# A change to a kernel

A Trainium2 kernel in Tile for eight cores. Each change is traced through the code before it is run; then its result is given, and at the end why.

## The inputs

From the reference program:

~~~python
D_MODEL = 1024
BATCH = 1
SEQ = 256
DEPTH = 2
N_A_LAYERS = DEPTH // 2
N_B_LAYERS = DEPTH - N_A_LAYERS
N_DENSE = (DEPTH + 1) // 2
N_MOE = DEPTH // 2
DN_HEADS = 8
DN_DK = 128
DN_DV = 128
DN_CONV = 4
DN_CHUNK = 64
SW_Q_HEADS = 16
SW_KV_HEADS = 4
SW_HEAD_DIM = 64
SW_WINDOW = 128
SW_BLOCK = 128
D_FF = 2816
N_EXPERTS = 8
TOP_K = 2
D_EXPERT = 2816
DEEP_ALPHA = (2 * DEPTH) ** 0.25
DEEP_BETA = (8 * DEPTH) ** -0.25
LN_EPS = 1e-5
RMS_EPS = 1e-6
kernel_name = "yoco_deltanet_swa_sink_alibi_moe_deepnorm"
_drawn_inputs = setup_float32
def setup_float32(seed: int = 0) -> dict:
    key = jax.random.key(0)
    ks = jax.random.split(key, 20)
    f32 = jnp.float32
    D = D_MODEL
    def nrm(k, shape, scale):
        return jax.random.normal(k, shape, f32) * scale
    dn_in_width = 2 * DN_HEADS * DN_DK + 2 * DN_HEADS * DN_DV + 2 * DN_HEADS
    dt = jnp.exp(jax.random.uniform(ks[3], (N_A_LAYERS, DN_HEADS), f32,
                                    math_log(1e-3), math_log(1e-1)))
    dt_bias = dt + jnp.log(-jnp.expm1(-dt))
    n_kv = SW_KV_HEADS * SW_HEAD_DIM
    w_k = nrm(ks[7], (D, n_kv), D ** -0.5)
    w_v = nrm(ks[8], (D, n_kv), D ** -0.5 * DEEP_BETA)
    return {
        "x": jax.random.normal(ks[0], (BATCH, SEQ, D), f32),
        "dn_w_in": nrm(ks[1], (N_A_LAYERS, D, dn_in_width), D ** -0.5),
        "dn_conv_w": nrm(ks[2], (N_A_LAYERS, DN_CONV, 2 * DN_HEADS * DN_DK + DN_HEADS * DN_DV), DN_CONV ** -0.5),
        "dn_a_log": jnp.log(jax.random.uniform(ks[4], (N_A_LAYERS, DN_HEADS), f32, 1.0, 16.0)),
        "dn_dt_bias": dt_bias,
        "dn_norm_w": 1.0 + nrm(ks[5], (N_A_LAYERS, DN_DV), 0.02),
        "dn_w_out": nrm(ks[6], (N_A_LAYERS, DN_HEADS * DN_DV, D), (DN_HEADS * DN_DV) ** -0.5 * DEEP_BETA),
        "w_kv_shared": jnp.concatenate([w_k, w_v], axis=1),
        "sw_w_q": nrm(ks[9], (N_B_LAYERS, D, SW_Q_HEADS * SW_HEAD_DIM), D ** -0.5),
        "sw_sinks": nrm(ks[10], (N_B_LAYERS, SW_Q_HEADS), 1.0),
        "sw_w_out": nrm(ks[11], (N_B_LAYERS, SW_Q_HEADS * SW_HEAD_DIM, D), (SW_Q_HEADS * SW_HEAD_DIM) ** -0.5 * DEEP_BETA),
        "ffn_w_gu": nrm(ks[12], (N_DENSE, D, 2 * D_FF), D ** -0.5),
        "ffn_w_down": nrm(ks[13], (N_DENSE, D_FF, D), D_FF ** -0.5 * DEEP_BETA),
        "moe_w_router": nrm(ks[14], (N_MOE, D, N_EXPERTS), D ** -0.5),
        "moe_w_gu": nrm(ks[15], (N_MOE, N_EXPERTS, D, 2 * D_EXPERT), D ** -0.5),
        "moe_w_down": nrm(ks[16], (N_MOE, N_EXPERTS, D_EXPERT, D), D_EXPERT ** -0.5 * DEEP_BETA),
        "ln_g": 1.0 + nrm(ks[17], (DEPTH, 2, D), 0.02),
        "ln_b": nrm(ks[18], (DEPTH, 2, D), 0.02),
    }
def setup_float32(seed=0):
    import zlib
    import numpy as np
    out = dict(_drawn_inputs(seed))
    spreads = {}
    factors = {'dn_norm_w': 8.0, 'sw_sinks': 4.658}
    for name, (base, spread) in spreads.items():
        noise = np.random.default_rng([zlib.crc32(name.encode()), seed]).standard_normal(out[name].shape)
        drawn = base * np.exp(spread * noise) if base else spread * noise
        out[name] = __import__('jax').numpy.asarray(drawn.astype(out[name].dtype))
    for name, factor in factors.items():
        out[name] = (out[name] * factor).astype(out[name].dtype)
    return out
def setup_inputs():
    return {k: jnp.asarray(v).astype(jnp.bfloat16) for k, v in setup_float32(0).items()}
~~~

## The kernel

This version passes the check below. Parts that the changes do not touch are left out, as marked.

~~~python
import math
import concourse.bass as bass
from concourse import mybir
BF = mybir.dt.bfloat16
F32 = mybir.dt.float32
AF = mybir.ActivationFunctionType
OP = mybir.AluOpType
AX = mybir.AxisListType
A8 = ("core_a", "core_b", "hbm")
G8 = [list(range(8))]
ALPHA = 4.0 ** 0.25
CAP = 96
NEG = -1.0e30
BUDGET = 720000
WIDE = 2000000
HEAT_AG = 30
HEAT_A2A = 12
def input_shard_spec():
    return {
        "dn_a_log": (None, A8),
        "dn_dt_bias": (None, A8),
        "sw_w_q": (None, None, A8),
        "sw_sinks": (None, A8),
        "ffn_w_down": (None, A8, None),
        "moe_w_gu": (None, A8, None, None),
        "moe_w_down": (None, A8, None, None),
    }
def dump(nc, name, ap):
    pass
def kernel(tc, ins, outs):
    nc = tc.nc
    pid = nc.partition_id()
    with tc.sbuf_pool(name="sb", bufs=1) as sb, tc.sbuf_pool(name="ov", bufs=1) as ov, tc.psum_pool(name="psum", bufs=7) as pp, tc.psum_pool(name="hot", bufs=1) as hp:
        build(tc, nc, pid, ins, outs, sb, ov, pp, hp)
def build(tc, nc, pid, ins, outs, sb, ov, pp, hotp):
    strict = [True]
    class Eng:
        def __init__(self, e):
            self.e = e
        def __getattr__(self, n):
            f = getattr(self.e, n)
            def call(*a, **k):
                r = f(*a, **k)
                if strict[0]:
                    tc.keep_in_program_order(r)
                return r
            return call
    V, S, T, P = Eng(nc.vector), Eng(nc.scalar), Eng(nc.tensor), Eng(nc.gpsimd)
    def ps(shape, dt=F32):
        return pp.tile(shape, dt, tag="ps", name="ps")
    def st(shape, dt, name):
        return sb.tile(shape, dt, name=name, tag=name)
    cur = [None, None]
    def open_phase(name):
        if cur[0] is not None:
            cur[0].__exit__(None, None, None)
        cur[0] = tc.sbuf_pool(name=name, bufs=1, reuse_waits="tile")
        cur[1] = cur[0].__enter__()
    def tt(shape, dt, name, bufs=1):
        return cur[1].tile(shape, dt, name=name, tag=name, bufs=bufs)
    open_phase("dn")
    def exchange(pairs, kind):
        with tc.collective(replica_groups=G8, shared_outs=[o for o, _ in pairs], sems=len(pairs)) as cc:
            incs = []
            for r, (o, i) in zip(cc.sems, pairs):
                if kind == "ag":
                    incs.append(cc.remote_dma_broadcast_einops(o, i, remote_sem=r, repeat="R p f -> S p R f"))
                else:
                    incs.append(cc.remote_dma_broadcast_einops(o, i, remote_sem=r, rearrange="R p S f -> S p R f"))
            for r, (o, _), inc in zip(cc.sems, pairs, incs):
                cc.wait_inc(r, inc, acquire=[o])
    def ot(shape, name, off):
        return ov.tile(shape, BF, name=name, tag=name, offset=off)
# ... lines 74 to 79 left out
    wq = st([128, 8, 128], BF, "wq")
    wkk = st([128, 8, 2, 64], BF, "wkk")
    wv = st([128, 8, 64], BF, "wv")
    wr = st([128, 8, 9], BF, "wr")
    rows = st([65, 128], BF, "rows")
    crow = st([4, 3, 128], BF, "crow")
    adt = st([128, 2], BF, "adt")
    snk = st([128, 2], BF, "snk")
    xA = [st([128, 8, 4, 32], BF, f"xA{h}") for h in range(2)]
    xB = [st([128, 8, 4, 32], BF, f"xB{h}") for h in range(2)]
    LNEXP, SILU = "natural_log_exp_and_others", "silu_and_others"
    S.preload_act_table_set(LNEXP)
    last = [None]
    def actv(*args, **kw):
        last[0] = S.activation(*args, **kw)
        return last[0]
    def order(b, a, sync=False):
        cls = mybir.DependencyClass.Sync if sync else mybir.DependencyClass.NoSync
        tc.add_manual_dep(b.ins, a.ins.name, mybir.DependencyInfo(cls, mybir.DependencyReason.DATA), reason="order")
    def preload(name):
        order(S.preload_act_table_set(name), last[0])
    dma = nc.sync.dma_start
    window = []
    budget = [WIDE]
    gate = [None]
    def bulk(out, in_):
        d = dma(out=out, in_=in_)
        n = 2
        for v in out.shape:
            n *= v
        j = len(window) - 1
        tot = n
        while j >= 0 and tot + window[j][1] <= budget[0]:
            tot += window[j][1]
            j -= 1
        if j >= 0:
            order(d, window[j][0], True)
        if gate[0] is not None:
            order(d, gate[0], True)
            gate[0] = None
        window.append((d, n))
    w_in = ins["dn_w_in"][0]
    sdma = nc.scalar.dma_start
    dma(out=x_tm[:, 0, :], in_=ins["x"][0][0:128, :])
    sdma(out=crow[:], in_=ins["dn_conv_w"][0].rearrange("w (c n) -> w c n", c=3)[:, :, bass.ds(pid * 128, 128)])
    dma(out=x_tm[:, 1, :], in_=ins["x"][0][128:256, :])
    sdma(out=adt[:, 0:1], in_=ins["dn_a_log"][0:1, :].to_broadcast([128, 1]))
    dma(out=wba[:], in_=w_in[:, 4096:4112].rearrange("(k p) c -> p k c", p=128))
    sdma(out=adt[:, 1:2], in_=ins["dn_dt_bias"][0:1, :].to_broadcast([128, 1]))
    for part in (1, 0, 2, 3):
        dma(out=w4[:, :, part, :], in_=w_in[:, bass.ds(pid * 128 + part * 1024, 128)].rearrange("(k p) c -> p k c", p=128))
    dma(out=rows[0:32, :], in_=ins["ln_g"].rearrange("l j (k p) -> (l j k) p", p=128))
    dma(out=rows[32:64, :], in_=ins["ln_b"].rearrange("l j (k p) -> (l j k) p", p=128))
    dma(out=rows[64:65, :], in_=ins["dn_norm_w"][0:1, :])
    for i in range(8):
# ... lines 135 to 147 left out
    bulk(wr[:, :, 0:8], ins["moe_w_router"][0].rearrange("(k p) c -> p k c", p=128))
    bulk(snk[:], ins["sw_sinks"][0:1, :].to_broadcast([128, 2]))
    wgc = []
    wuc = []
    gsrc = ins["moe_w_gu"][0, 0]
    dsrc = ins["moe_w_down"][0, 0]
    def load_gu(i, pool):
        for lst, base, nm in ((wgc, 0, "mg"), (wuc, 2816, "mu")):
            t = pool.tile([128, 8, 256], BF, name=f"{nm}{i}", tag=f"{nm}{i}")
            for h in range(4):
                bulk(t[:, 2 * h:2 * h + 2, :], gsrc[256 * h:256 * h + 256, base + i * 256:base + (i + 1) * 256].rearrange("(k p) c -> p k c", p=128))
            lst.append(t)
    ones = st([128, 128], BF, "ones")
    ones128 = tt([128, 128], BF, "ones128")
    onesn = st([128, 128], BF, "onesn")
    onesp = st([128, 128], BF, "onesp")
    identf = st([128, 128], F32, "identf")
    identa = st([128, 128], F32, "identa")
    ident = st([128, 128], BF, "ident")
    onesf = st([128, 128], F32, "onesf")
    ustr = st([128, 128], BF, "ustr")
# ... lines 169 to 175 left out
    hot = hotp.tile([128, 512], F32, name="hot", tag="hot")
    def heat(n):
        for _ in range(n):
            T.matmul(hot[:, 0:128], lhsT=ones[:], rhs=ones[:], start=True, stop=True)
    def aff(out, in_, pattern, base, cm, cmp, fill=0.0):
        P.affine_select(out=out, in_=in_, pattern=pattern, compare_op=cmp, fill=fill, base=base, channel_multiplier=cm)
    V.memset(ones[:], 1.0)
    P.memset(onesf[:], 1.0)
    aff(identf[:], onesf[:], [[-1, 128]], 0, 1, OP.is_equal)
    V.memset(zerof[:], 0.0)
    V.memset(one_c[:], 1.0)
# ... lines 187 to 191 left out
    V.memset(onesp[:], 1.0 / 1024)
    V.tensor_copy(ident[:], identf[:])
    mA = tt([128, 128], F32, "mA")
    mL = tt([128, 128], F32, "mL")
    mN = tt([128, 128], F32, "mN")
    mQ = tt([128, 128], F32, "mQ")
    def blk(t):
        return t[:].rearrange("p (j i) -> p j i", i=16)
    pad = tt([128, 3, 259], BF, "pad")
    aff(uincf[:], onesf[:], [[1, 128]], 0, -1, OP.is_ge)
    P.memset(pad[:, :, 0:3], 0.0)
    aff(mA[:], zerof[:], [[1, 128]], 0, -1, OP.is_gt, NEG)
    aff(blk(mA), blk(mA), [[-16, 8], [0, 16]], 0, 1, OP.is_ge, NEG)
    aff(mL[:], zerof[:], [[-1, 128]], 0, 1, OP.is_gt, -NEG)
    aff(blk(mL), blk(mL), [[16, 8], [0, 16]], 15, -1, OP.is_ge, -NEG)
    aff(blk(mN), blk(zerof), [[-16, 8], [0, 16]], -16, 1, OP.is_ge, -NEG)
    aff(mQ[:], zerof[:], [[1, 128]], 0, -1, OP.is_ge, NEG)
    heat(12)
    xT = tt([128, 8, 256], BF, "xT")
    cwc = tt([128, 12], F32, "cwc")
    for a in range(2):
        for h, cp in enumerate((V.tensor_copy, S.copy)):
            pt = ps([128, 4, 128], BF)
            for k in range(4):
                T.transpose(pt[:, k, :], x_tm[:, a, (4 * h + k) * 128:(4 * h + k + 1) * 128], ident[:])
            cp(xT[:, 4 * h:4 * h + 4, a * 128:(a + 1) * 128], pt[:])
        if a == 0:
            pc2 = ps([128, 12], BF)
            for c in range(3):
                T.transpose(pc2[:, 4 * c:4 * c + 4], crow[:, c, :], ident[0:4, 0:4])
            V.tensor_copy(cwc[:], pc2[:])
    cdiag = tt([128, 12, 128], BF, "cdiag")
    def conv_diag(part, eng):
        for i in range(part * 4, part * 4 + 4):
            if eng is S:
                S.mul(cdiag[:, i, :], ident[:], cwc[:, i:i + 1])
            else:
                eng.tensor_scalar(out=cdiag[:, i, :], in0=ident[:], scalar1=cwc[:, i:i + 1], scalar2=None, op0=OP.mult)
    wsel = tt([128, 8, 2], BF, "wsel")
    V.tensor_copy(wsel[:, :, 0:1], wba[:, :, bass.ds(pid, 1)])
    V.tensor_copy(wsel[:, :, 1:2], wba[:, :, bass.ds(pid + 8, 1)])
    conv_diag(0, P)
    conv_diag(2, P)
    P.tensor_scalar(out=identa[:], in0=identf[:], scalar1=ALPHA, scalar2=None, op0=OP.mult)
    aff(ustrf[:], onesf[:], [[1, 128]], 0, -1, OP.is_gt)
    P.tensor_copy(ustr[:], ustrf[:])
    slt = st([128, 16], F32, "slt")
    for h in range(16):
        P.memset(slt[:, h:h + 1], 2.0 ** (-8.0 * (h + 1) / 16))
    dist = st([128, 3, 128], F32, "dist")
    msk = st([128, 3, 128], F32, "msk")
    P.iota(dist[:], pattern=[[0, 3], [-1, 128]], base=0, channel_multiplier=1, allow_small_or_imprecise_dtypes=True)
    P.tensor_scalar(out=dist[:, 1, :], in0=dist[:, 1, :], scalar1=128.0, scalar2=None, op0=OP.add)
    P.memset(msk[:], 0.0)
    for b in (0, 2):
        aff(msk[:, b, :], msk[:, b, :], [[-1, 128]], 0, 1, OP.is_ge, -NEG)
    aff(msk[:, 1, :], msk[:, 1, :], [[1, 128]], 0, -1, OP.is_gt, -NEG)
    iot = st([128, 256], F32, "iot")
    P.iota(iot[:], pattern=[[1, 256]], base=1, channel_multiplier=0, allow_small_or_imprecise_dtypes=True)
    bap = ps([128, 2, 2])
    for a in range(2):
        for k in range(8):
            T.matmul(bap[:, a, :], lhsT=xT[:, k, a * 128:(a + 1) * 128], rhs=wsel[:, k, :], start=(k == 0), stop=(k == 7))
    adtf = tt([128, 2], F32, "adtf")
    ea = tt([128, 1], F32, "ea")
    nea = tt([128, 1], F32, "nea")
    vv = tt([128, 2, 2], F32, "vv")
    sa = tt([128, 2, 2], F32, "sa")
    sp = tt([128, 2, 2], F32, "sp")
    V.tensor_copy(adtf[:], adt[:])
    V.tensor_scalar(out=vv[:, :, 0:1], in0=bap[:, :, 0:1], scalar1=-1.0, scalar2=None, op0=OP.mult)
    V.tensor_scalar(out=vv[:, :, 1:2], in0=bap[:, :, 1:2], scalar1=adtf[:, 1:2], scalar2=None, op0=OP.add)
    V.scalar_tensor_tensor(out=sa[:], in0=vv[:], scalar=-1.0, in1=vv[:], op0=OP.mult, op1=OP.min)
    actv(ea[:], adtf[:, 0:1], AF.Exp)
    actv(sa[:], sa[:], AF.Exp)
    actv(sa[:], sa[:], AF.Ln, bias=one_c[:])
    V.tensor_scalar(out=nea[:], in0=ea[:], scalar1=-1.0, scalar2=None, op0=OP.mult)
    conv_diag(1, V)
    qkvT = tt([128, 3, 256], BF, "qkvT")
    hc = tt([128, 4, 256], F32, "hc")
    sg = tt([128, 4, 256], F32, "sg")
    def proj(part):
        pj = ps([128, 256])
        for k in range(8):
            T.matmul(pj[:], lhsT=w4[:, k, part, :], rhs=xT[:, k, :], start=(k == 0), stop=(k == 7))
        return pj
    def conv(part):
        cv = ps([128, 256])
        for i in range(4):
            T.matmul(cv[:], lhsT=cdiag[:, part * 4 + i, :], rhs=pad[:, part, i:i + 256], start=(i == 0), stop=(i == 3))
        return cv
    def clamp(part, src):
        V.tensor_scalar(out=hc[:, part, :], in0=src[:], scalar1=-80.0, scalar2=None, op0=OP.max)
    def sig_exp(part):
        actv(sg[:, part, :], hc[:, part, :], AF.Exp, scale=-1.0)
    def sig_ln(part):
        actv(sg[:, part, :], sg[:, part, :], AF.Ln, bias=one_c[:])
    def sig_fin(part):
        actv(sg[:, part, :], sg[:, part, :], AF.Exp, scale=-1.0)
    def silu_mul(part, out):
        P.tensor_tensor(out=out, in0=hc[:, part, :], in1=sg[:, part, :], op=OP.mult)
# ... lines 293 to 295 left out
    def l2sum(part):
        ss = ps([128, 256])
        T.matmul(ss[:], lhsT=(ones if part else ones128)[:], rhs=sq[:, part, :], start=True, stop=True)
        return ss
    def l2rs(part, ss):
        actv(rr[:, part, :], ss[:], AF.Ln, bias=(eps_rms if part else eps_q)[:])
        actv(rr[:, part, :], rr[:, part, :], AF.Exp, scale=-0.5)
    g = tt([128, 2], F32, "g")
    beta = tt([128, 2], F32, "beta")
# ... lines 305 to 309 left out
    V.tensor_copy(pad[:, 1, 3:259], pj[:])
    V.scalar_tensor_tensor(out=sp[:], in0=vv[:], scalar=0.0, in1=sa[:], op0=OP.max, op1=OP.add)
    V.tensor_scalar(out=g[:].unsqueeze(2), in0=sp[:, :, 1:2], scalar1=nea[:], scalar2=None, op0=OP.mult)
    actv(beta[:].unsqueeze(2), sp[:, :, 0:1], AF.Exp, scale=-1.0)
    preload(SILU)
    for a in range(2):
        V.tensor_scalar(out=gb[:, a, :], in0=onesf[:], scalar1=g[:, a:a + 1], scalar2=None, op0=OP.mult)
# ... lines 317 to 321 left out
    for a in range(2):
        V.tensor_scalar(out=bdg[:, a, :], in0=ident[:], scalar1=beta[:, a:a + 1], scalar2=None, op0=OP.mult)
    cv = conv(1)
    actv(qkvT[:, 1, :], cv[:], AF.Silu)
    preload(LNEXP)
    for a in range(2):
        T.matmul(gbp[:, a, :], lhsT=gb[:, a, :], rhs=uincf[:], start=True, stop=True)
    T.matmul(gbp[:, 2:4, :].rearrange("p a s -> p (a s)"), lhsT=ones[:], rhs=bdg[:].rearrange("p a s -> p (a s)"), start=True, stop=True)
    V.tensor_tensor(out=sq[:, 1, :], in0=qkvT[:, 1, :], in1=qkvT[:, 1, :], op=OP.mult)
    ss1 = l2sum(1)
    V.tensor_scalar(out=nbeta[:], in0=beta[:], scalar1=-1.0, scalar2=None, op0=OP.mult)
# ... lines 333 to 337 left out
    egr = tt([128, 128], F32, "egr")
    def expo(dst, m):
        for a in range(2):
            V.scalar_tensor_tensor(out=dst[:, a, :], in0=gbp[:, a, :], scalar=gc[:, a:a + 1], in1=m[:], op0=OP.subtract, op1=OP.add)
# ... lines 342 to 348 left out
    V.tensor_tensor(out=qkn[:, 1, :], in0=qkvT[:, 1, :], in1=rr[:, 1, :], op=OP.mult)
    V.scalar_tensor_tensor(out=fA[:], in0=eA[:], scalar=-1.0, in1=gbp[:, 2:4, :], op0=OP.mult, op1=OP.mult)
# ... lines 351 to 361 left out
    RN = []
    for a in range(2):
        p = tt([128, 2, 128], BF, f"pw{a}_0")
        V.tensor_tensor(out=p[:, 0, :], in0=gmk[a][:], in1=fA[:, a, :], op=OP.mult)
        V.scalar_tensor_tensor(out=p[:, 1, :], in0=gmk[a][:], scalar=nbeta[:, a:a + 1], in1=eL[:, a, :], op0=OP.mult, op1=OP.mult)
# ... lines 367 to 369 left out
        P.tensor_tensor(out=y[:], in0=p[:, 0, :], in1=ident[:], op=OP.add)
# ... lines 371 to 511 left out
        V.tensor_tensor(out=t[:], in0=gq[:, a, :], in1=eQ[:, a, :], op=OP.mult)
# ... lines 513 to 517 left out
    WT = tt([128, 128], BF, "WT")
# ... lines 519 to 525 left out
    V.tensor_tensor(out=v1[:], in0=uw[:, 0:128], in1=u1[:], op=OP.subtract)
# ... lines 527 to 539 left out
        V.scalar_tensor_tensor(out=oz[:, a, :], in0=oT[a][:], scalar=lnc[:, 64:65], in1=sg[:, 3, a * 128:(a + 1) * 128], op0=OP.mult, op1=OP.mult)
# ... lines 541 to 544 left out
        V.tensor_tensor(out=ogf[:, a * 128:(a + 1) * 128], in0=oz[:, a, :], in1=orr[:, a, :], op=OP.mult)
# ... lines 546 to 550 left out
    for j in range(2):
        V.scalar_tensor_tensor(out=bias[:, j, :], in0=dist[:].rearrange("p a s -> p (a s)"), scalar=slo[:, j:j + 1], in1=msk[:].rearrange("p a s -> p (a s)"), op0=OP.mult, op1=OP.add)
    snkf = st([128, 2], F32, "snkf")
    V.tensor_scalar(out=snkf[:], in0=snk[:], scalar1=-1.0, scalar2=None, op0=OP.mult)
# ... lines 555 to 561 left out
    def residual_psum(xr):
        rs = []
        for h in range(2):
            r = ps([128, 128])
            T.matmul(r[:], lhsT=identa[:], rhs=xr[:, 4 * h:4 * h + 4, :].rearrange("p k t -> p (k t)"), start=True, stop=False, skip_group_check=True)
            rs.append(r)
        return rs
    def out_proj(rs, w, o):
        for k in range(8):
            for h in range(8):
                T.matmul(rs[k // 4][:, (k % 4) * 32:(k % 4 + 1) * 32], lhsT=w[:, h, k * 128:(k + 1) * 128], rhs=o[:, h, :], start=False, stop=(h == 7), skip_group_check=True)
    def sum_parts(rs, fi):
        for h in range(2):
            for r in range(8):
                T.matmul(rs[h][:], lhsT=ident[:], rhs=fi[h][:, r, :], start=False, stop=(r == 7), skip_group_check=True)
    def layer_norm(rs, idx, name, need_f32=True):
        rb = tt([128, 2, 8, 32], BF, f"rb{name}")
        stp = [ps([128, 32]) for _ in range(2)]
        hs = [slice(0, 4), slice(4, 8)]
        r3 = [r[:].rearrange("p (k t) -> p k t", t=32) for r in rs]
        V.tensor_copy(rb[:, 0, hs[0], :], r3[0])
        actv(rb[:, 1, hs[0], :], r3[0], AF.Square)
        V.tensor_copy(rb[:, 0, hs[1], :], r3[1])
        V.tensor_tensor(out=rb[:, 1, hs[1], :], in0=rb[:, 0, hs[1], :], in1=rb[:, 0, hs[1], :], op=OP.mult)
# ... lines 586 to 588 left out
        for h in range(2):
            for k in range(8):
                T.matmul(rs[h][:].rearrange("p (k t) -> p k t", t=32), lhsT=onesn[:], rhs=rb[:, 0, k, :].unsqueeze(1).to_broadcast([128, 4, 32]), start=False, stop=(k == 7), skip_group_check=True)
        va = tt([128, 32], F32, f"va{name}")
        actv(va[:], stp[0][:], AF.Square)
        V.tensor_tensor(out=va[:], in0=stp[1][:], in1=va[:], op=OP.subtract)
        rs_ = tt([128, 32], F32, f"rs{name}")
        actv(rs_[:], va[:], AF.Ln, bias=eps_ln[:])
        actv(rs_[:], rs_[:], AF.Exp, scale=-0.5)
        rc = tt([128, 8, 32], F32, f"rc{name}")
        rn = tt([128, 8, 32], F32, f"rn{name}")
        yb = [st([128, 4, 32], BF, f"yb{name}{h}") for h in range(2)]
        def col(o, h):
            return lnc[:, o + idx * 8 + 4 * h:o + idx * 8 + 4 * h + 4].unsqueeze(2).to_broadcast([128, 4, 32])
        for h in range(2):
            V.tensor_tensor(out=rc[:, hs[h], :], in0=r3[h], in1=col(0, h), op=OP.mult)
        for h in range(2):
            V.tensor_tensor(out=rn[:, hs[h], :], in0=rc[:, hs[h], :], in1=rs_[:].unsqueeze(1).to_broadcast([128, 4, 32]), op=OP.mult)
        for h in range(2):
            V.tensor_tensor(out=yb[h][:], in0=rn[:, hs[h], :], in1=col(32, h), op=OP.add)
        y = None
        if need_f32:
            y = st([128, 8, 32], F32, f"y{name}")
            for h in range(2):
                V.tensor_tensor(out=y[:, hs[h], :], in0=rn[:, hs[h], :], in1=col(32, h), op=OP.add)
        return y, yb
    def gather_x(xa, yb):
        exchange([(xa[h][:].rearrange("p r k t -> p r (k t)"), yb[h][:].rearrange("p k t -> p (k t)")) for h in range(2)], "ag")
    def xk(xa, k):
        return xa[k // 4][:, :, k % 4, :]
    r1 = residual_psum(xres)
    out_proj(r1, wo1, oga)
    x1, x1b = layer_norm(r1, 0, "a")
    preload(SILU)
    cur[0].__exit__(None, None, None)
    cur[0] = None
    late_cm = tc.sbuf_pool(name="late", bufs=1, reuse_waits="tile")
    late = late_cm.__enter__()
    wo2 = late.tile([128, 8, 1024], BF, name="wo2", tag="wo2")
    for i in range(8):
        for h in range(2):
            bulk(wo2[:, i, 512 * h:512 * h + 512], ins["sw_w_out"][0][128 * i:128 * i + 128, 512 * h:512 * h + 512])
    for i in range(4, 11):
        load_gu(i, sb if i < 8 else late)
    open_phase("mid")
    gather_x(xA, x1b)
    heat(HEAT_AG)
    act = tt([128, 3, 256], BF, "act")
    fs = ((0, 128), (128, 128), (256, 96))
    for i, (f0, fn) in enumerate(fs):
        gu = ps([128, 2, 256])
        for kh in range(2):
            for j in range(2):
                for k in range(4 * kh, 4 * kh + 4):
                    T.matmul(gu[0:fn, j, :], lhsT=fgu[:, k, j * 352 + f0:j * 352 + f0 + fn], rhs=xk(xA, k), start=(k == 0 and j == 0), stop=(k == 7), skip_group_check=True)
        sg_ = tt([128, 256], F32, f"sg{i}")
        actv(sg_[0:fn, :], gu[0:fn, 0, :], AF.Silu)
        V.tensor_tensor(out=act[0:fn, i, :], in0=sg_[0:fn, :], in1=gu[0:fn, 1, :], op=OP.mult)
    preload(LNEXP)
    fo = [tt([128, 8, 4, 32], BF, f"fo{h}") for h in range(2)]
    hps = [ps([128, 2, 256]) for _ in range(4)]
    def down(kp, i):
        f0, fn = fs[i]
        for kk in range(2):
            k = kp * 2 + kk
            T.matmul(hps[kp][:, kk, :], lhsT=fdn[0:fn, i, k * 128:(k + 1) * 128], rhs=act[0:fn, i, :], start=(i == 0 and kk == 0), stop=(i == 2), skip_group_check=True)
    for i in range(2):
        for kp in range(4):
            down(kp, i)
    for kp in range(4):
        down(kp, 2)
        cp = V.tensor_copy if kp % 2 else S.copy
        cp(fo[kp // 2][:, :, (kp % 2) * 2:(kp % 2) * 2 + 2, :].rearrange("p s k t -> p k s t"), hps[kp][:].rearrange("p k (s t) -> p k s t", t=32))
    fi = [t[:].rearrange("p r k t -> p r (k t)") for t in xB]
    exchange([(fi[h], fo[h][:].rearrange("p s k t -> p s (k t)")) for h in range(2)], "a2a")
    r2 = residual_psum(x1)
    heat(HEAT_A2A)
    sum_parts(r2, fi)
    x2, x2b = layer_norm(r2, 1, "b")
    open_phase("att")
    gather_x(xB, x2b)
    heat(HEAT_AG)
    qT = tt([128, 256], BF, "qT")
    kT = tt([128, 256], BF, "kT")
# ... lines 673 to 677 left out
    for kh in range(2):
        ks = range(4 * kh, 4 * kh + 4)
        for k in ks:
            T.matmul(pq[:], lhsT=wq[:, k, :], rhs=xk(xB, k), start=(k == 0), stop=(k == 7))
        for k in ks:
            T.matmul(pk[:], lhsT=wkk[:, k, :, :].rearrange("p a c -> p (a c)"), rhs=xk(xB, k), start=(k == 0), stop=(k == 7))
    S.mul(qT[:], pq[:], -0.125)
    V.tensor_copy(kT[:], pk[:])
    def vproj(ks):
        for k in ks:
            T.matmul(pv[:], lhsT=wv[:, k, :], rhs=xk(xB, k), start=(k == 0), stop=(k == 7))
    vproj(range(0, 5))
    halves = (slice(0, 128), slice(128, 384))
    prs = (slice(0, 64), slice(64, 128))
    scs = []
    for j in range(2):
# ... lines 694 to 696 left out
        T.matmul(sc[:, 128:384], lhsT=qT[pr, 128:256], rhs=kT[pr, 0:256], start=True, stop=True)
        scs.append(sc)
    vproj(range(5, 8))
    S.copy(vT[:], pv[:])
    pvt = ps([128, 2, 64], BF)
    for a in range(2):
        T.transpose(pvt[:, a, :], vT[:, a * 128:(a + 1) * 128], ident[0:64, 0:64])
    sbias = [tt([128, 386], F32, f"sbias{j}") for j in range(2)]
    pbs = [tt([128, 386], BF, f"pbf{j}") for j in range(2)]
# ... lines 706 to 717 left out
    for j in range(2):
        for b, cs in enumerate(halves):
            V.tensor_tensor_reduce(out=sbias[j][:, keys[b]], in0=scs[j][:, cs], in1=bias[:, j, cs], scale=1.0, scalar=snkf[:, j:j + 1], op0=OP.add, op1=OP.min, accum_out=mx[:, j, b:b + 1])
            actv(pbs[j][:, wide[b]], sbias[j][:, wide[b]], AF.Exp, scale=-1.0, bias=mx[:, j, b:b + 1], accum_out=den[:, j, b:b + 1])
    V.tensor_copy(vt[:], pvt[:])
    for j in range(2):
        pT = ps([128, 3, 128], BF)
        for b, c in enumerate((0, 129, 257)):
            T.transpose(pT[:, b, :], pbs[j][:, c:c + 128], ident[:])
        V.reciprocal(den[:, j, :], den[:, j, :])
        V.tensor_tensor(out=rdb[:, j, :, :], in0=ones[:].rearrange("p (b c) -> p b c", b=2), in1=den[:, j, :].unsqueeze(2).to_broadcast([128, 2, 64]), op=OP.mult)
        (S.copy if j else V.tensor_copy)(pTs[j][:], pT[:])
    rdp = ps([128, 256])
    for j in range(2):
        for b in range(2):
            T.matmul(rdp[prs[j], b * 128:(b + 1) * 128], lhsT=rdb[:, j, b, :], rhs=ident[:], start=True, stop=True)
    S.copy(rds[:], rdp[:])
    op_ = ps([128, 256])
    for j in range(2):
        pr = prs[j]
        T.matmul(op_[pr, 0:128], lhsT=vt[:, 0, :], rhs=pTs[j][:, 0, :], start=True, stop=True)
        T.matmul(op_[pr, 128:256], lhsT=vt[:, 0, :], rhs=pTs[j][:, 1, :], start=True, stop=False)
        T.matmul(op_[pr, 128:256], lhsT=vt[:, 1, :], rhs=pTs[j][:, 2, :], start=False, stop=True)
    V.tensor_tensor(out=obf, in0=op_[:], in1=rds[:], op=OP.mult)
    oba = st([128, 8, 32], BF, "oba")
    exchange([(oba[:], ob[:])], "a2a")
    r3 = residual_psum(x2)
    out_proj(r3, wo2, oba)
    x3, x3b = layer_norm(r3, 2, "c")
    wdc = [ot([128, 2, 1024], f"md{i}", 4096 * i) for i in range(11)]
    md_todo = [(h, i, j) for h in range(2) for i in range(11) for j in range(2)]
    def load_md(n):
        for h, i, j in md_todo[:n]:
            bulk(wdc[i][:, j, 512 * h:512 * h + 512], dsrc[i * 256 + j * 128:i * 256 + j * 128 + 128, 512 * h:512 * h + 512])
        del md_todo[:n]
    load_md(8)
    open_phase("moe")
    gather_x(xA, x3b)
    heat(HEAT_AG)
    lg = ps([128, 2, 9])
    xtm = tt([128, 2, 1024], BF, "xtm")
    def logits(kh):
        for k in range(4 * kh, 4 * kh + 4):
            for a in range(2):
                for r in range(4):
                    gate[0] = T.matmul(lg[32 * r:32 * r + 32, a, :], lhsT=xA[kh][:, 4 * a + r, k % 4, :], rhs=wr[:, k, :], start=(k == 0 and a == 0), stop=(k == 7), skip_group_check=True)
    def tok_major(a, h):
        pt = ps([128, 4, 128], BF)
        for k in range(4):
            for r in range(4):
                T.transpose(pt[32 * r:32 * r + 32, k, :], xA[h][:, 4 * a + r, k, :], ident[:])
        return pt
    def tok_evac(a, h, pt, cp):
        cp(xtm[:, a, 512 * h:512 * h + 512], pt[:].rearrange("p k t -> p (k t)"))
    logits(0)
    logits(1)
    budget[0] = WIDE
    load_md(36)
    p00 = tok_major(0, 0)
    tok_evac(0, 0, p00, S.copy)
    p01 = tok_major(0, 1)
    p10 = tok_major(1, 0)
    tok_evac(1, 0, p10, S.copy)
    p11 = tok_major(1, 1)
    m8 = tt([128, 2, 8], F32, "m8")
    lgs = tt([128, 2, 9], F32, "lgs")
    V.tensor_copy(lgs[:], lg[:])
    for a in range(2):
        V.max(out=m8[:, a, :], in_=lgs[:, a, 0:8])
    mask = tt([128, 2], BF, "mask")
    V.tensor_tensor(out=mask[:].unsqueeze(2), in0=lgs[:, :, 8:9], in1=m8[:, :, 1:2], op=OP.is_ge)
    tok_evac(0, 1, p01, V.tensor_copy)
    pos = ps([128, 2])
    T.matmul(pos[:, 0:2], lhsT=ustr[:], rhs=mask[:], start=True, stop=False, skip_group_check=True)
    T.matmul(pos[:, 1:2], lhsT=ones[:], rhs=mask[:, 0:1], start=False, stop=True, skip_group_check=True)
    posm = tt([128, 2], F32, "posm")
    V.scalar_tensor_tensor(out=posm[:], in0=pos[:], scalar=1.0, in1=mask[:], op0=OP.add, op1=OP.mult)
    tok_evac(1, 1, p11, S.copy)
    gt = tt([128, 2], F32, "gt")
    dd = tt([128, 2, 2], F32, "dd")
    def gates():
        V.tensor_tensor(out=dd[:, :, 0:1], in0=m8[:, :, 1:2], in1=m8[:, :, 0:1], op=OP.subtract)
        V.tensor_tensor(out=dd[:, :, 1:2], in0=lgs[:, :, 8:9], in1=m8[:, :, 0:1], op=OP.subtract)
        actv(dd[:], dd[:], AF.Exp)
        preload(SILU)
        V.tensor_scalar(out=gt[:].unsqueeze(2), in0=dd[:, :, 0:1], scalar1=1.0, scalar2=None, op0=OP.add)
        V.reciprocal(gt[:], gt[:])
        V.tensor_tensor(out=gt[:].unsqueeze(2), in0=gt[:].unsqueeze(2), in1=dd[:, :, 1:2], op=OP.mult)
    mo = [tt([128, 8, 4, 32], BF, f"mo{h}") for h in range(2)]
    C = CAP
    Pm = tt([128, 2, C], BF, "Pm")
    Pg = tt([128, 2, C], BF, "Pg")
    PgT = tt([C, 256], BF, "PgT")
    xg = tt([128, 8, C], BF, "xg")
    ac = tt([128, 22, C], BF, "ac")
    for a in range(2):
        V.tensor_scalar(out=Pm[:, a, :], in0=iot[:, 0:C], scalar1=posm[:, a:a + 1], scalar2=None, op0=OP.is_equal)
    for h in range(2):
        xp = ps([128, 4, C])
        for kk in range(4):
            k = h * 4 + kk
            for a in range(2):
                T.matmul(xp[:, kk, :], lhsT=xtm[:, a, k * 128:(k + 1) * 128], rhs=Pm[:, a, :], start=(a == 0), stop=(a == 1))
        (S.copy if h else V.tensor_copy)(xg[:, h * 4:h * 4 + 4, :], xp[:])
    heat(8)
    gates()
    for a in range(2):
        V.tensor_scalar(out=Pg[:, a, :], in0=iot[:, 0:C], scalar1=posm[:, a:a + 1], scalar2=gt[:, a:a + 1], op0=OP.is_equal, op1=OP.mult)
    def gate_up(f):
        i, o = f // 2, (f % 2) * 128
        gu = ps([128, 2, C])
        for j, w in enumerate((wgc[i], wuc[i])):
            for k in range(8):
                T.matmul(gu[:, j, :], lhsT=w[:, k, o:o + 128], rhs=xg[:, k, :], start=(k == 0), stop=(k == 7))
        sg_ = tt([128, C], F32, "msg", 3)
        actv(sg_[:], gu[:, 0, :], AF.Silu)
        V.tensor_tensor(out=ac[:, f, :], in0=sg_[:], in1=gu[:, 1, :], op=OP.mult)
    for f in range(22):
        gate_up(f)
        if f == 3:
            pgt = ps([C, 256], BF)
            for a in range(2):
                T.transpose(pgt[:, a * 128:(a + 1) * 128], Pg[:, a, :], ident[:])
            V.tensor_copy(PgT[:], pgt[:])
    preload(LNEXP)
    ysb = tt([C, 1024], BF, "ysb")
    cps_ = (S.copy, V.tensor_copy)
    def moe_down(m):
        yt = ps([128, C])
        for f in range(22):
            T.matmul(yt[:], lhsT=wdc[f // 2][:, f % 2, m * 128:(m + 1) * 128], rhs=ac[:, f, :], start=(f == 0), stop=(f == 21))
        y = tt([128, C], BF, "yts", 3)
        cps_[m % 2](y[:], yt[:])
        return y
    def turn(m, y):
        tr = ps([C, 128], BF)
        T.transpose(tr[:], y[:], ident[:])
        cps_[m % 2](ysb[:, m * 128:(m + 1) * 128], tr[:])
    def combine(q):
        hp = ps([128, 2, 256])
        for kk in range(2):
            k = 2 * q + kk
            T.matmul(hp[:, kk, :], lhsT=ysb[:, k * 128:(k + 1) * 128], rhs=PgT[:], start=True, stop=True)
        o = (q % 2) * 2
        cps_[q % 2](mo[q // 2][:, :, o:o + 2, :].rearrange("p s k t -> p k s t"), hp[:].rearrange("p k (s t) -> p k s t", t=32))
    yts = []
    for m in range(8):
        yts.append(moe_down(m))
        if m >= 1:
            turn(m - 1, yts[m - 1])
        if m >= 3 and m % 2:
            combine((m - 3) // 2)
    turn(7, yts[7])
    combine(3)
    mi = fi
    exchange([(mi[h], mo[h][:].rearrange("p s k t -> p s (k t)")) for h in range(2)], "a2a")
    r4 = residual_psum(x3)
    heat(HEAT_A2A)
    sum_parts(r4, mi)
    _, x4b = layer_norm(r4, 3, "d", need_f32=False)
    fin = [tt([32, 512], BF, f"fin{h}") for h in range(2)]
    for h in range(2):
        ft = ps([32, 4, 128], BF)
        for k in range(4):
            T.transpose(ft[:, k, :], x4b[h][:, k, :], ident[:])
        (V.tensor_copy if h else S.copy)(fin[h][:], ft[:].rearrange("p k t -> p (k t)"))
    fall = [ot([32, 8, 512], f"fall{h}", 8192 * h) for h in range(2)]
    exchange([(fall[h][:], fin[h][:]) for h in range(2)], "ag")
    for h in range(2):
        dma(out=outs[0][0].rearrange("(r p) d -> p r d", p=32)[:, :, 512 * h:512 * h + 512], in_=fall[h][:])
    cur[0].__exit__(None, None, None)
    late_cm.__exit__(None, None, None)
~~~

## The check

Each version is built for the chip and then run in the instruction-level simulator with its race detector on. The run must end, and the outputs must be finite and agree with the reference within bounds. A version can fail by a data race, a semaphore race, a deadlock, NaN or inf, wrong values, a read of memory that it has not written, or a refusal by the build. The simulator fills memory that was never written with NaN and refuses most reads of bytes that still belong to an earlier tile. Tile gives a tile its slot at its first write; tiles of one tag take their slots in the order in which the code first writes them, while other ready work may be reordered; a deadlock over slots is found when the kernel is built.

## Change 1, to the kernel above

~~~diff
--- before.py
+++ after.py
@@ -9,7 +9,6 @@
 A8 = ("core_a", "core_b", "hbm")
 G8 = [list(range(8))]
 ALPHA = 4.0 ** 0.25
-CAP = 96
 NEG = -1.0e30
 BUDGET = 720000
 WIDE = 2000000
@@ -104,6 +103,7 @@
     gate = [None]
     def bulk(out, in_):
         d = dma(out=out, in_=in_)
+        tc.keep_in_program_order(d)
         n = 2
         for v in out.shape:
             n *= v
@@ -246,7 +246,7 @@
     for b in (0, 2):
         aff(msk[:, b, :], msk[:, b, :], [[-1, 128]], 0, 1, OP.is_ge, -NEG)
     aff(msk[:, 1, :], msk[:, 1, :], [[1, 128]], 0, -1, OP.is_gt, -NEG)
-    iot = st([128, 256], F32, "iot")
+    iot = st([128, 256], BF, "iot")
     P.iota(iot[:], pattern=[[1, 256]], base=1, channel_multiplier=0, allow_small_or_imprecise_dtypes=True)
     bap = ps([128, 2, 2])
     for a in range(2):
@@ -624,7 +624,9 @@
     cur[0] = None
     late_cm = tc.sbuf_pool(name="late", bufs=1, reuse_waits="tile")
     late = late_cm.__enter__()
-    wo2 = late.tile([128, 8, 1024], BF, name="wo2", tag="wo2")
+    ov2_cm = tc.sbuf_pool(name="ov2", bufs=1)
+    ov2 = ov2_cm.__enter__()
+    wo2 = ov2.tile([128, 8, 1024], BF, name="wo2", tag="wo2", offset=0)
     for i in range(8):
         for h in range(2):
             bulk(wo2[:, i, 512 * h:512 * h + 512], ins["sw_w_out"][0][128 * i:128 * i + 128, 512 * h:512 * h + 512])
@@ -787,11 +789,15 @@
     mask = tt([128, 2], BF, "mask")
     V.tensor_tensor(out=mask[:].unsqueeze(2), in0=lgs[:, :, 8:9], in1=m8[:, :, 1:2], op=OP.is_ge)
     tok_evac(0, 1, p01, V.tensor_copy)
-    pos = ps([128, 2])
+    pos = ps([128, 3])
     T.matmul(pos[:, 0:2], lhsT=ustr[:], rhs=mask[:], start=True, stop=False, skip_group_check=True)
+    for a in range(2):
+        T.matmul(pos[:, 2:3], lhsT=ones[:], rhs=mask[:, a:a + 1], start=False, stop=(a == 1), skip_group_check=True)
     T.matmul(pos[:, 1:2], lhsT=ones[:], rhs=mask[:, 0:1], start=False, stop=True, skip_group_check=True)
     posm = tt([128, 2], F32, "posm")
-    V.scalar_tensor_tensor(out=posm[:], in0=pos[:], scalar=1.0, in1=mask[:], op0=OP.add, op1=OP.mult)
+    ext = tt([1, 3], mybir.dt.int32, "ext")
+    extf = tt([1, 2], F32, "extf")
+    V.scalar_tensor_tensor(out=posm[:], in0=pos[:, 0:2], scalar=1.0, in1=mask[:], op0=OP.add, op1=OP.mult)
     tok_evac(1, 1, p11, S.copy)
     gt = tt([128, 2], F32, "gt")
     dd = tt([128, 2, 2], F32, "dd")
@@ -804,71 +810,112 @@
         V.reciprocal(gt[:], gt[:])
         V.tensor_tensor(out=gt[:].unsqueeze(2), in0=gt[:].unsqueeze(2), in1=dd[:, :, 1:2], op=OP.mult)
     mo = [tt([128, 8, 4, 32], BF, f"mo{h}") for h in range(2)]
-    C = CAP
-    Pm = tt([128, 2, C], BF, "Pm")
-    Pg = tt([128, 2, C], BF, "Pg")
-    PgT = tt([C, 256], BF, "PgT")
-    xg = tt([128, 8, C], BF, "xg")
-    ac = tt([128, 22, C], BF, "ac")
-    for a in range(2):
-        V.tensor_scalar(out=Pm[:, a, :], in0=iot[:, 0:C], scalar1=posm[:, a:a + 1], scalar2=None, op0=OP.is_equal)
+    Pm = tt([128, 2, 256], BF, "Pm")
+    Pg = tt([128, 2, 256], BF, "Pg")
+    PgT = tt([128, 2, 256], BF, "PgT")
+    ac = ov2.tile([128, 22, 256], BF, name="ac", tag="ac", offset=0)
+    xg = ov2.tile([128, 8, 256], BF, name="xg", tag="xg", offset=11264)
+    ysb = tt([128, 2, 1024], BF, "ysb")
+    sgs = [tt([128, 256], F32, f"msg{i}") for i in range(2)]
+    yts = [tt([128, 256], BF, f"yts{i}") for i in range(3)]
+    for t in sgs + yts:
+        P.memset(t[:], 0.0)
+    P.memset(ysb[:, 1, :], 0.0)
+    cps_ = (S.copy, V.tensor_copy)
+    V.tensor_scalar(out=ext[:, 0:1], in0=pos[0:1, 2:3], scalar1=1.0, scalar2=None, op0=OP.max)
+    for a in range(2):
+        V.tensor_scalar(out=Pm[:, a, :], in0=iot[:], scalar1=posm[:, a:a + 1], scalar2=None, op0=OP.is_equal)
+    for i, w in ((1, 127.0), (2, 255.0)):
+        V.tensor_scalar(out=extf[:, i - 1:i], in0=pos[0:1, 2:3], scalar1=128.0, scalar2=w, op0=OP.is_gt, op1=OP.mult)
+    V.tensor_scalar(out=ext[:, 1:3], in0=extf[:], scalar1=1.0, scalar2=None, op0=OP.add)
+    xps = [ps([128, 4, 128]) for _ in range(2)]
     for h in range(2):
-        xp = ps([128, 4, C])
         for kk in range(4):
             k = h * 4 + kk
             for a in range(2):
-                T.matmul(xp[:, kk, :], lhsT=xtm[:, a, k * 128:(k + 1) * 128], rhs=Pm[:, a, :], start=(a == 0), stop=(a == 1))
-        (S.copy if h else V.tensor_copy)(xg[:, h * 4:h * 4 + 4, :], xp[:])
-    heat(8)
+                T.matmul(xps[h][:, kk, :], lhsT=xtm[:, a, k * 128:(k + 1) * 128], rhs=Pm[:, a, 0:128], start=(a == 0), stop=(a == 1))
+        cps_[1 - h](xg[:, h * 4:h * 4 + 4, 0:128], xps[h][:])
+    ET = mybir.EngineType
+    shapes = {}
+    for e, et in ((T, ET.PE), (S, ET.Activation), (V, ET.DVE)):
+        loads, (n_, m2, m3) = nc.values_load_multi_w_load_instructions(ext[0:1, :], engines=(et,), min_val=1, max_val=256, skip_runtime_bounds_check_because="a count of 256 tokens, at least 1")
+        for ld in loads:
+            tc.keep_in_program_order(ld)
+        want = [[(1, n_)], [(1, m2)]]
+        if e is T:
+            want.append([(1, m3)])
+        else:
+            want += [[(1, m2), (128, 4)], [(1, m2), (256, 4)]]
+        regs = [e.e.shape_register(i) for i in range(len(want))]
+        e.move_shape(regs, want)
+        shapes[e] = regs
+    def cut(e, i, ap):
+        return ap.shape_from_register(shapes[e][i])
+    def copy_cut(e, i, out, in_, o=None):
+        out, in_ = cut(e, i if o is None else o, out), cut(e, i, in_)
+        if e is S:
+            S.activation(out, in_, AF.Copy)
+        else:
+            V.tensor_copy(out, in_)
+    xqs = [ps([128, 4, 128]) for _ in range(2)]
+    for h in range(2):
+        for kk in range(4):
+            k = h * 4 + kk
+            for a in range(2):
+                T.matmul(cut(T, 1, xqs[h][:, kk, :]), lhsT=xtm[:, a, k * 128:(k + 1) * 128], rhs=cut(T, 1, Pm[:, a, 128:256]), start=(a == 0), stop=(a == 1))
+        copy_cut((V, S)[h], 2, xg[:, h * 4:h * 4 + 4, 128:256], xqs[h][:], 3)
     gates()
     for a in range(2):
-        V.tensor_scalar(out=Pg[:, a, :], in0=iot[:, 0:C], scalar1=posm[:, a:a + 1], scalar2=gt[:, a:a + 1], op0=OP.is_equal, op1=OP.mult)
+        V.tensor_scalar(out=Pg[:, a, :], in0=iot[:], scalar1=posm[:, a:a + 1], scalar2=gt[:, a:a + 1], op0=OP.is_equal, op1=OP.mult)
     def gate_up(f):
         i, o = f // 2, (f % 2) * 128
-        gu = ps([128, 2, C])
+        gu = ps([128, 2, 256])
         for j, w in enumerate((wgc[i], wuc[i])):
             for k in range(8):
-                T.matmul(gu[:, j, :], lhsT=w[:, k, o:o + 128], rhs=xg[:, k, :], start=(k == 0), stop=(k == 7))
-        sg_ = tt([128, C], F32, "msg", 3)
-        actv(sg_[:], gu[:, 0, :], AF.Silu)
+                T.matmul(cut(T, 0, gu[:, j, :]), lhsT=w[:, k, o:o + 128], rhs=cut(T, 0, xg[:, k, :]), start=(k == 0), stop=(k == 7))
+        sg_ = sgs[f % 2]
+        actv(cut(S, 0, sg_[:]), cut(S, 0, gu[:, 0, :]), AF.Silu)
         V.tensor_tensor(out=ac[:, f, :], in0=sg_[:], in1=gu[:, 1, :], op=OP.mult)
+    def moe_down(m):
+        yt = ps([128, 256])
+        for f in range(22):
+            T.matmul(cut(T, 0, yt[:]), lhsT=wdc[f // 2][:, f % 2, m * 128:(m + 1) * 128], rhs=cut(T, 0, ac[:, f, :]), start=(f == 0), stop=(f == 21))
+        copy_cut((S, V)[m % 2], 0, yts[m % 3][:], yt[:])
+    def turn(m):
+        y = yts[m % 3]
+        c = slice(m * 128, (m + 1) * 128)
+        tr = ps([128, 128], BF)
+        T.transpose(tr[:], y[:, 0:128], ident[:])
+        cps_[m % 2](ysb[:, 0, c], tr[:])
+        tr2 = ps([128, 128], BF)
+        T.matmul(cut(T, 1, tr2[:]), lhsT=y[:, 128:256], rhs=cut(T, 1, ident[:]), start=True, stop=True, is_transpose=True)
+        copy_cut((S, V)[m % 2], 1, ysb[:, 1, c], tr2[:])
+    def combine(ks):
+        hp = ps([128, len(ks), 256])
+        for kk, k in enumerate(ks):
+            T.matmul(hp[:, kk, :], lhsT=ysb[:, 0, k * 128:(k + 1) * 128], rhs=PgT[:, 0, :], start=True, stop=False)
+            T.matmul(cut(T, 2, hp[:, kk, :]), lhsT=ysb[:, 1, k * 128:(k + 1) * 128], rhs=cut(T, 2, PgT[:, 1, :]), start=False, stop=True)
+        q, o = ks[0] // 4, ks[0] % 4
+        dst = mo[q][:, :, o:o + len(ks), :].rearrange("p s k t -> p k s t")
+        cps_[ks[0] // 2 % 2](dst, hp[:].rearrange("p k (s t) -> p k s t", t=32))
     for f in range(22):
         gate_up(f)
         if f == 3:
-            pgt = ps([C, 256], BF)
-            for a in range(2):
-                T.transpose(pgt[:, a * 128:(a + 1) * 128], Pg[:, a, :], ident[:])
+            pgt = ps([128, 2, 256], BF)
+            for h in range(2):
+                for a in range(2):
+                    T.transpose(pgt[:, h, a * 128:(a + 1) * 128], Pg[:, a, h * 128:(h + 1) * 128], ident[:])
             V.tensor_copy(PgT[:], pgt[:])
     preload(LNEXP)
-    ysb = tt([C, 1024], BF, "ysb")
-    cps_ = (S.copy, V.tensor_copy)
-    def moe_down(m):
-        yt = ps([128, C])
-        for f in range(22):
-            T.matmul(yt[:], lhsT=wdc[f // 2][:, f % 2, m * 128:(m + 1) * 128], rhs=ac[:, f, :], start=(f == 0), stop=(f == 21))
-        y = tt([128, C], BF, "yts", 3)
-        cps_[m % 2](y[:], yt[:])
-        return y
-    def turn(m, y):
-        tr = ps([C, 128], BF)
-        T.transpose(tr[:], y[:], ident[:])
-        cps_[m % 2](ysb[:, m * 128:(m + 1) * 128], tr[:])
-    def combine(q):
-        hp = ps([128, 2, 256])
-        for kk in range(2):
-            k = 2 * q + kk
-            T.matmul(hp[:, kk, :], lhsT=ysb[:, k * 128:(k + 1) * 128], rhs=PgT[:], start=True, stop=True)
-        o = (q % 2) * 2
-        cps_[q % 2](mo[q // 2][:, :, o:o + 2, :].rearrange("p s k t -> p k s t"), hp[:].rearrange("p k (s t) -> p k s t", t=32))
-    yts = []
+    groups = {3: (0, 1), 4: (2, 3), 6: (4, 5), 7: (6,)}
     for m in range(8):
-        yts.append(moe_down(m))
+        moe_down(m)
         if m >= 1:
-            turn(m - 1, yts[m - 1])
-        if m >= 3 and m % 2:
-            combine((m - 3) // 2)
-    turn(7, yts[7])
-    combine(3)
+            turn(m - 1)
+        if m in groups:
+            combine(groups[m])
+    turn(7)
+    combine((7,))
     mi = fi
     exchange([(mi[h], mo[h][:].rearrange("p s k t -> p s (k t)")) for h in range(2)], "a2a")
     r4 = residual_psum(x3)
@@ -886,4 +933,5 @@
     for h in range(2):
         dma(out=outs[0][0].rearrange("(r p) d -> p r d", p=32)[:, :, 512 * h:512 * h + 512], in_=fall[h][:])
     cur[0].__exit__(None, None, None)
+    ov2_cm.__exit__(None, None, None)
     late_cm.__exit__(None, None, None)
~~~

### Trace

**Step 1. The hunks.**
- `CAP` goes; its users are in the last hunk.
- `bulk` pins its DMA in program order.
- `iot` becomes bf16.
- `wo2` moves from `late` to a new pool `ov2` at offset 0.
- `pos` grows to 3 columns, with two more matmuls. New tiles `ext` (int32, [1, 3]) and `extf` ([1, 2]) appear.
- The MoE section moves to 256 columns. `ac` and `xg` go in `ov2`; `sgs`, `yts` and half of `ysb` are zeroed. Registers give runtime widths through `cut`, and `xqs`, `tr2`, `PgT[:, 1]` and new combine groups appear.
- `ov2_cm` is closed at the end, before `late_cm`.

**Step 2. Leftover uses of `CAP` or `C`.** The replaced block held every printed use. No name is left dangling.

**Step 3. Can the pinned bulk DMAs form a cycle?** `order(d, window[j][0], True)` points only to earlier bulks. `gate[0]` is the last logits matmul, written before `load_md(36)`. The `wo2` loads need space that earlier `dn` work frees. Every printed edge points backwards, so no cycle appears.

**Step 4. bf16 `iot`.** Values are 1 to 256. Bf16 has eight significant bits, so 255 and 256 are both exact. `posm` is fp32 and at most 256. The equality test stays exact, also for `Pg`.

**Step 5. Overlay in `ov2`.** `wo2` takes 8·1024·2 = 16384 bytes. `ac` takes 22·256·2 = 11264, and `xg` takes 8·256·2 = 4096 from 11264 to 15360. The two new tiles are disjoint and fit under `wo2`. The last reader of `wo2` is `out_proj(r3, wo2, oba)`, before `xg` is first written, and tile dependencies carry that wait. The other growth is small: `Pm`, `Pg`, `PgT`, `ysb`, `sgs` and `yts` come to about 10.5 KiB, while `ac` and `xg` leave the phase.

**Step 6. Does the third `pos` column accumulate properly?** The first matmul has `start=True` on columns 0:2 and clears the bits of the whole bank; the Trainium skill's PSUM page gives that region. Column 2 then has clear bits: `a=0` overwrites, `a=1` adds. Column 1 had its bit set by the first matmul, so the later matmul adds. Column 2 holds the token count on every partition.

**Step 7. Register values.** For a count of 64: `ext[0]` = max(64, 1) = 64; the `is_gt 128` test gives 0, so `ext[1:3]` = 1, 1. For 130: 130, 127+1 = 128, 255+1 = 256. All lie in 1..256. VectorE may write int32 to SBUF and read PSUM partition 0. Each engine loads after all three entries are written, since `ext[:, 1:3]` precedes the loads.

**Step 8. Second half of the gather.** With count 64, `cut(T, 1, xqs...)` writes one column per `kk`. The copy uses `[(1, m2), (128, 4)]` on the source and `[(1, m2), (256, 4)]` on `xg`, matching the row pitches 128 and 256. It reads only the four columns written. `gate_up` later reads `xg` columns 0:64, all from the fixed first half. With 130 it reads 0:130, all written too.

**Step 9. `gate_up(0)`, count 64.** `gu` is [128, 2, 256] fp32, 2048 bytes, one bank. `cut(T, 0, gu[:, j, :])` writes columns 0:64 of each half. ScalarE reads `cut(S, 0, gu[:, 0, :])`, the same 64. The next line is `V.tensor_tensor(out=ac[:, f, :], in0=sg_[:], in1=gu[:, 1, :], op=OP.mult)`, with no `cut`.
It reads 256 columns of each input. Who wrote `sg_` columns 64:256? `P.memset(t[:], 0.0)` did. Who wrote `gu[:, 1, 64:256]` under this tile? The eight matmuls per `j` stop at 64, `start=True` clears bits and not data, and no memset touches `gu`. Those 192 columns hold what an earlier `ps` tile in the slot left.

**Step 10. Does anything make that read harmless?** Numerically it is mostly so: `moe_down` uses `cut(T, 0, ac[:, f, :])`, so the tail of `ac` is never consumed, whatever zero times the leftover gives. The check is stricter, for it refuses a read of bytes that still belong to an earlier tile. A runtime-width write replaces only the bytes it moves. One doubt stays: ownership may be recorded from the static 256-wide pattern, which the printed lines do not settle. The same read recurs for f = 10 and f = 21; only a count of 256 avoids it, while the passing 96 slots suggest counts well below that.

**Step 11. `moe_down`, `turn`.** `copy_cut` reads `yt` at the width written. `yts` columns beyond that are the memset zeros, and the three buffers keep them because the width is constant. `tr` reads columns 0:128, all initialised. For width 1, `tr2` gets one column and one is copied. The skill's PSUM page says an odd-count 2-byte transpose also zeroes the neighbouring half-word, which nobody reads. `ysb[:, 1, :]` is zero elsewhere.

**Step 12. `combine`.** Groups at m = 3, 4, 6, 7 need turns up to 1, 3, 5, 6; those done are 2, 3, 5, 6. The final `(7,)` follows `turn(7)`. Within `hp`, `kk=0` finishes before `kk=1` clears the bank's bits. With width 1 the second matmul adds zero to column 0. Destination offsets are 0, 2, then 0, 2, 3, covering all eight `k`. `pgt` is written in full. These close.

**Step 13. PSUM slots.** `xps` and `xqs` take two each, and the four `p` tiles are evacuated by then. Seven slots suffice, with no tile waiting on a later one.

**Step 14. Weighing.** Arithmetic, overlay, widths and slots hold. The one fault is the uncut VectorE read of `gu[:, 1, :]` in the first `gate_up`, over columns no instruction wrote for that tile. The forecast is a refused stale read there. The remaining doubt is how ownership is kept for runtime-width writes; if it is kept by static pattern, the values come out right.

Verdict before the run: it reads memory that it has not written, or goes out of bounds (chance of passing: 42 in 100).

### Result

The version read memory that it had not written, or went out of bounds.

~~~text
concourse.bass_interp.WorkerFailure: Worker process crashed during simulation: 1 (exit code 1), 2 (exit code 1), 3 (exit code 1), 4 (exit code 1), 5 (exit code 1), 6 (exit code 1), 7 (exit code 1), 8 (exit code 1)
Worker 1 raised RuntimeError: Attempt to read data for psum tensor ps_1827 (id: 96) accessed memory that's potentially conflicting with
- ps_1003 (line 49, id: 61)
(The other workers' errors are in this exception's `raised`, and on stderr.)
~~~

## Trying a fix

Step 9 found this fault: `ps_1827` is most likely the `gu` tile of `gate_up(0)`, and `ps_1003` an earlier tile from the `ps` helper at line 49, still owning bytes past the runtime width. The repair tried here writes that tail before `V.tensor_tensor` reads all 256 columns.

~~~diff
--- before.py
+++ after.py
@@ -871,4 +871,5 @@
         i, o = f // 2, (f % 2) * 128
         gu = ps([128, 2, 256])
+        V.memset(gu[:, 1, :], 0.0)
         for j, w in enumerate((wgc[i], wuc[i])):
             for k in range(8):
~~~

The memset writes all 256 columns of `gu[:, 1, :]`; the matmuls then overwrite the runtime width, since `start=True` with `k == 0` never adds. The tail gives zero times zero. No SBUF or slot is added, and VectorE's program order stays free of a wait on a later tile. The remaining risk is a fault hidden until now in `turn` or `combine`, such as the one-column transpose. Chance of passing: 80 in 100.

The patched version passed the check.

The pass confirms that the whole fault lay in columns of `gu[:, 1, :]` that were read unwritten; the patched version was not run on a chip. The memset gives that read written bytes and keeps the runtime widths. By the code the outputs are the same without it, so it only satisfies the check. It gives up an overlap: matmuls of `gate_up(f)` now wait for a memset queued behind the product of `f - 1`. Copying `gu[:, 1, :]` with `copy_cut` into a zeroed SBUF tile would be another way, not tried here.

## Why change 1 failed

Bytes of a fresh PSUM tile that nothing has written still belong to the slot's earlier user, and a read of them is refused. The rule comes from the stated check. By the code a chip would not be harmed: the stale product lands only in the tail of `ac`, and `moe_down` reads `cut(T, 0, ac[:, f, :])`. In the original kernel the matmuls wrote all `C` columns that the read covered.

The trace in hindsight. The forecast was right, and step 9 decided it. Step 10 also gives the correct reason why the values would survive.

Step 1 is false in "its users are in the last hunk". `C = CAP` and its uses stand in the hunk before the last; the last one only adds `ov2_cm.__exit__`.

Step 5's 10.5 KiB recounts to 10752 bytes, which is the new total of those tiles. Their growth is 5696, against 5760 freed by `ac` and `xg`.

The failing result, with the pass of the patched version, settles step 10's doubt: a register-width write did not claim the whole static pattern. Step 3's "need space that earlier `dn` work frees" is a guess about placement.

To carry over. When a change gives the writes into a fresh tile a runtime width, in PSUM or in SBUF, check that every reader is cut to no more than that width, or that all the columns it reads were written beforehand under that tile. A zero in the other operand does not satisfy the simulator.
